# A change to a kernel

A Trainium2 kernel in raw Bass. Each change is traced through the code before it is run; then its result is given, and at the end why.

## The inputs

From the reference program:

~~~python
D_MODEL = 1024
BATCH = 1
SEQ = 512
DEPTH = 1
MIX_WIDTH = D_MODEL
HEAD_DIM = 64
N_HEADS = (MIX_WIDTH // 2) // HEAD_DIM
N_KV_HEADS = 2
ATTN_WIDTH = N_HEADS * HEAD_DIM
KV_WIDTH = N_KV_HEADS * HEAD_DIM
CONV_CH = MIX_WIDTH - ATTN_WIDTH
CONV_GROUPS = CONV_CH // HEAD_DIM
CONV_W = 31
IN_WIDTH = ATTN_WIDTH + 2 * KV_WIDTH + 2 * CONV_CH
Q_BLOCK = 128
GRID_W = 64
ROPE_THETA = 10000.0
ROPE_AXIS_DIM = HEAD_DIM // 2
N_KEYS = 128
N_EXPERTS = N_KEYS * N_KEYS
PEER_HEADS = 8
PEER_DQ = 256
PEER_TOPK = 16
TOKEN_CHUNK = 128
EPS = 1e-6
NORM_EPS = 1e-6
RWKV_HEAD = 64
RWKV_HEADS = D_MODEL // RWKV_HEAD
RWKV_DIM = RWKV_HEADS * RWKV_HEAD
DECAY_LORA = 64
ICLR_LORA = 64
GATE_LORA = 160
GN_EPS = 64e-5
RWKV_SPLIT = (RWKV_DIM, RWKV_DIM, RWKV_DIM, DECAY_LORA, ICLR_LORA, GATE_LORA)
RWKV_COLS = sum(RWKV_SPLIT)
NSA_HEAD = 64
NSA_HEADS = D_MODEL // NSA_HEAD
NSA_GROUPS = 4
NSA_HPG = NSA_HEADS // NSA_GROUPS
NSA_KV = NSA_GROUPS * NSA_HEAD
CMP_BLOCK = 32
SLC_BLOCK = 64
def setup_inputs(seed=0):
    out = dict(first_inputs(seed))
    for name, value in second_inputs(seed + 1).items():
        if name != "x":
            out[name + "_2"] = value
    return out
def setup_inputs(seed=0):
    import zlib
    import numpy as np
    out = dict(_drawn_inputs(seed))
    spreads = {}
    factors = {'q_norm_g': 7.224,
     'k_norm_g': 7.859,
     'conv_ln_b': 3.293,
     'rwkv_ln_b_2': 3.805,
     'cmp_pos_k_2': 8.0,
     'ffn_conv_b_2': 3.555}
    for name, (base, spread) in spreads.items():
        noise = np.random.default_rng([zlib.crc32(name.encode()), seed]).standard_normal(out[name].shape)
        drawn = base * np.exp(spread * noise) if base else spread * noise
        out[name] = __import__('jax').numpy.asarray(drawn.astype(out[name].dtype))
    for name, factor in factors.items():
        out[name] = (out[name] * factor).astype(out[name].dtype)
    return out
~~~

## The kernel

This version passes the check below. Parts that the changes do not touch are left out, as marked.

~~~python
import math
from contextlib import ExitStack
import numpy as np
import concourse.bass as bass
from concourse import mybir
F32 = mybir.dt.float32
BF16 = mybir.dt.bfloat16
U32 = mybir.dt.uint32
ALU = mybir.AluOpType
ACT = mybir.ActivationFunctionType
AX = mybir.AxisListType.X
P = 128
D = 1024
S = 512
NT = S // P
KD = D // P
EPS = 1e-6
HD = 64
NH, NKV = 8, 2
ATT = NH * HD
QKV = ATT + 2 * NKV * HD
CONV_CH = 512
KC = CONV_CH // P
TAPS = 31
# ... lines 25 to 28 left out
GROUP = 4
# ... lines 30 to 33 left out
DT = S - P
TCH = 32
RW_COLS = 3360
# ... lines 37 to 43 left out
NEG = -1e30
# ... lines 45 to 49 left out
COLUMN_AT = {}
_at = 0
for _name, _length in COLUMN_VECTORS:
    COLUMN_AT[_name] = _at
    _at += -(-_length // P)
CONV_AT = _at
# ... lines 56 to 68 left out
class Core:
    def __init__(self, nc, dram, ctx):
        self.nc, self.dram, self.ctx = nc, dram, ctx
        self.ps = ctx.enter_context(nc.psum_tensor("banks", [P, 8, 512], F32))
        self.sems = []
        self.kept_sems = []
    def sb(self, name, shape, dt=F32):
        return self.ctx.enter_context(self.nc.sbuf_tensor(name, shape, dt))
# ... lines 77 to 90 left out
    k.cols = k.sb("cols", [P, N_COLUMNS])
# ... lines 92 to 99 left out
    k.ones1 = k.sb("one_a_row", [P, 1])
# ... lines 101 to 128 left out
        rows, cols = self.quarters[q], slice(0, self.run.width)
# ... lines 130 to 132 left out
        rows, cols = self.quarters[q], slice(0, self.run.width)
# ... lines 134 to 141 left out
class TileNorm:
    def __init__(self, k, ctx, name, gain, banks, xn, first=None):
        def sb(part, shape):
            return ctx.enter_context(k.nc.sbuf_tensor(f"{name}_{part}", shape, F32))
        self.k, self.gain, self.banks, self.xn = k, gain, banks, xn
        self.first = first
# ... lines 148 to 167 left out
    def scale(self, dve, t):
# ... lines 169 to 173 left out
        for h in range(2):
            half = slice(h * 512, (h + 1) * 512)
# ... lines 176 to 187 left out
        bank = self.k.ps[:, self.banks(t, h), :].rearrange("p (c t) -> p c t", t=P)
# ... lines 189 to 201 left out
class BankNorm:
    def __init__(self, k, ctx, name, gain, bank, tmp, junk):
        def sb(part, shape):
            return ctx.enter_context(k.nc.sbuf_tensor(f"{name}_{part}", shape, F32))
        self.k, self.gain, self.bank, self.tmp, self.junk = k, gain, bank, tmp, junk
# ... lines 207 to 236 left out
        for h, half in enumerate(halves):
# ... lines 238 to 241 left out
        for h, half in enumerate(halves):
# ... lines 243 to 251 left out
        self.before, self.enter = before, enter
        self.rows = rows or (lambda local: KD)
        self.sums = sums or (lambda local: (0, True, True))
def stream_product(k, name, runs, slots, first=None, lead=None, tail=None, along=None, beside=None, zeroed=None,
                   split=None, landing=None, later=None):
    nc, ps = k.nc, k.ps
    own = first is None or landing is not None
    if first is None:
        first = landing or First(k, name, runs[0], slots[0])
# ... lines 261 to 474 left out
class PostBetween:
# ... lines 476 to 503 left out
    def vector(self, dve, progress, take):
        post, norm = self.post, self.norm
        def own(t):
# ... lines 507 to 560 left out
        self.k, self.norm, self.first = k, norm, first
# ... lines 562 to 605 left out
        norm, first = self.norm, self.first
# ... lines 607 to 638 left out
NQK = NH + NKV
class MixIn:
    def __init__(self, k, ctx, qkv, ag):
        def sb(name, shape):
            return ctx.enter_context(k.nc.sbuf_tensor(name, shape, F32))
        self.k, self.qkv, self.ag = k, qkv, ag
# ... lines 645 to 680 left out
    def rotate_or_gate(self, dve, c, j, bank):
# ... lines 682 to 685 left out
        t, qkv, st, sq, rope, rot = j, self.qkv, self.st, self.sq, self.rope, self.rot
# ... lines 687 to 694 left out
        for half in range(2):
# ... lines 696 to 707 left out
TENSOR_TILES = 2
DIAG_RING = 4
def mix_heads_and_conv(k, mix, ahead):
    nc, ps = k.nc, k.ps
    qkv, rot, hp, glu_done, rotated = mix.qkv, mix.rot, mix.hp, mix.glu_done, mix.rotated
    with ExitStack() as stage:
        def sb(name, shape, dt=F32):
            return stage.enter_context(nc.sbuf_tensor(name, shape, dt))
        qT = sb("q_columns", [P, 4, S])
        kT = sb("k_columns", [P, 2, S])
        negmax = sb("att_negmax", [P, NT, NH])
        rowsum = sb("att_rowsum", [P, NT, NH])
# ... lines 720 to 723 left out
        vh = sb("att_v_hi", [P, NT, NKV * HD], BF16)
# ... lines 725 to 733 left out
        tap_hi = sb("conv_w_hi", [P, TENSOR_TILES * TAPS], BF16)
        tap_lo = sb("conv_w_lo", [P, TENSOR_TILES * TAPS])
        diag = sb("conv_diagonals", [P, DIAG_RING, 2, TENSOR_TILES, P], BF16)
        taps = k.cols[:, CONV_AT:CONV_AT + TENSOR_TILES * TAPS]
        glu_high = k.sem("conv_glu_high")
# ... lines 739 to 742 left out
        qk_turned = k.sem("qk_turned")
        qk_kept = k.sem("qk_kept")
        scored = k.sem("att_scored")
# ... lines 746 to 750 left out
        v_high = k.sem("att_v_high")
# ... lines 752 to 767 left out
        with nc.Block() as block:
# ... lines 769 to 790 left out
            def _(dve):
# ... lines 792 to 805 left out
                def over_sums(t):
                    dve.wait_ge(summed, NH * (t + 1))
                    link(dve.reciprocal(inv[:, t, :], rowsum[:, t, :]))
# ... lines 809 to 811 left out
                def keep_low(u):
# ... lines 813 to 815 left out
                    dve.tensor_tensor(probTl[:, u % 2], ps[:, 2 + u % 2, :].rearrange("p (s t) -> p s t", t=P),
                                      probTh[:, u % 2], ALU.subtract).then_inc(p_low, 1)
                dve.wait_ge(glu_high, 2)
                dve.tensor_tensor(tap_lo[:], taps, tap_hi[:], ALU.subtract).then_inc(glu_low, 1)
                dve.tensor_tensor(glu[1][:], hp[:, 0:TENSOR_TILES], glu[0][:], ALU.subtract).then_inc(glu_low, 1)
                dve.wait_ge(v_high, 1)
                dve.tensor_tensor(vl[:], qkv[:, :, NQK * HD:], vh[:], ALU.subtract).then_inc(v_low, 1)
                for u, (t, h) in enumerate(units):
                    dve.wait_ge(scored, u + 1)
                    dve.tensor_reduce(negmax[:, t, h:h + 1], ps[:, u % 2, :], AX, ALU.max, negate=True).then_inc(maxed, 1)
                    if u < TAPS:
# ... lines 827 to 834 left out
                for c in range(4):
                    dve.wait_ge(att_hi, c + 1)
                    dve.tensor_tensor(k.xl[:, c, :], ps[:, c, :], k.xh[:, c, :], ALU.subtract).then_inc(att_lo, 1)
# ... lines 838 to 845 left out
                for t in range(NT):
                    dve.tensor_scalar(cv[:, t, :], ps[:, 4 + t, :], mv[:, t, 0:1], ln[:, 2, t:t + 1],
                                      ALU.subtract, ALU.mult).then_inc(conv_scaled, 1)
                for c in range(KC):
                    dve.wait_ge(conv_act, 2 * c + 2)
# ... lines 851 to 861 stand in the diff
                    if u >= 2:
                        act.wait_ge(p_turned, u - 1)
                    act.activation(prob[:, u % 2, :], ps[:, u % 2, :], ACT.Exp, bias=negmax[:, t, h:h + 1],
                                   accum_out=rowsum[:, t, h:h + 1]).then_inc(expd, 1)
# ... lines 866 to 870 left out
                def diagonals(i):
                    if i >= TAPS:
                        return
                    if i == 0:
                        act.wait_ge(glu_low, 1)
                    if i >= DIAG_RING:
                        act.wait_ge(diag_used, i - DIAG_RING + 1)
                    for j in range(TENSOR_TILES):
# ... lines 879 to 890 stand in the diff
                        exponent(u + 1)
                    keep(u)
                    diagonals(u + DIAG_RING - 1)
                    if 8 <= u < 8 + QS:
                        ahead.high(act, u - 8)
                    if u == TAPS:
                        act.wait_ge(diag_used, TAPS)
                        for j in range(TENSOR_TILES):
                            act.activation(cv[:, j, :], ps[:, 4 + j, :], ACT.Identity, bias=k.col("conv_b", j)).then_inc(tiles_kept, 1)
# ... lines 900 to 904 left out
                for c in range(KC):
                    act.wait_ge(conv_back, c + 1)
                    act.activation(silu[:, c, :], ps[:, c, :], ACT.Silu, bias=k.col("conv_ln_b", c),
                                   scale=k.col("conv_ln_g", c)).then_inc(conv_act, 1)
# ... lines 909 to 911 left out
            def _(pe):
                for t in range(NT):
                    pe.wait_ge(rotated, t + 1)
                    for c in range(6):
                        last = pe.transpose(ps[:, c, t * P:(t + 1) * P], rot[:, t, c * P:(c + 1) * P], k.ident[:])
# ... lines 917 to 923 stand in the diff
                    pe.matmul(ps[:, u % 2, :], qT[lo:lo + HD, h // 2, t * P:(t + 1) * P],
                              kT[lo:lo + HD, h // 4, :], start=True, stop=True).then_inc(scored, 1)
                def turn(u):
# ... lines 927 to 932 left out
                def weigh(u):
# ... lines 934 to 940 left out
                    for s in range(NT):
                        for n, (p, v) in enumerate(((probTh, vh), (probTh, vl), (probTl, vh))):
                            last = pe.matmul(ps[:, 6 + t % 2, h * HD:(h + 1) * HD], p[:, u % 2, s, :],
                                             v[:, s, v0:v0 + HD], start=(s == 0 and n == 0), stop=(s == NT - 1 and n == 2))
# ... lines 945 to 950 stand in the diff
                        for n, (w, x) in enumerate(((0, 0), (0, 1), (1, 0))):
# ... lines 952 to 963 stand in the diff
                weigh(NU - 1)
                pe.wait_ge(normed, NT)
                for c in range(4):
# ... lines 967 to 970 left out
                pe.wait_ge(conv_done, (KC - 1 - TENSOR_TILES) * TAPS)
                pe.wait_ge(conv_last_done, TAPS)
# ... lines 973 to 985 left out
class EarlyColumns:
    def __init__(self, k, ctx, rows):
        def sb(name, shape, dt=F32):
            return ctx.enter_context(k.nc.sbuf_tensor(name, shape, dt))
# ... lines 990 to 1015 left out
    def low(self, eng, i):
# ... lines 1017 to 1020 left out
        eng.tensor_tensor(self.ul[:, n], self.u_raw[:, i % 4], self.uh[:, n], ALU.subtract).then_inc(self.u_lo, 1)
# ... lines 1022 to 1053 left out
def pick_experts(k, pq, sel, rows, early):
    nc, ps = k.nc, k.ps
    NHH = 2 * PH
    with ExitStack() as stage:
        def sb(name, shape, dt=F32):
            return stage.enter_context(nc.sbuf_tensor(name, shape, dt))
# ... lines 1060 to 1091 left out
        with nc.Block() as block:
# ... lines 1093 to 1129 left out
            def _(act):
# ... lines 1131 to 1141 left out
                for t in range(NT):
                    for n in range(PER_TILE):
# ... lines 1144 to 1147 left out
                        if n == PER_TILE - 3:
                            act.wait_ge(shifted, t + 1)
                            act.activation(ex[:, t % 2], top[:], ACT.Exp).then_inc(expd, 1)
# ... lines 1151 to 1248 left out
class ExpertRows:
    def __init__(self, k, ctx):
        def sb(name, shape, dt=F32):
            return ctx.enter_context(k.nc.sbuf_tensor(name, shape, dt))
# ... lines 1253 to 1257 left out
        self.first = sb("first_tile_normed", [P, D])
        self.index = sb("first_tile_rows", [P, 2, PH * TOPK], U32)
# ... lines 1260 to 1273 left out
def spread_gates(k, sel, rows, early):
    nc, ps = k.nc, k.ps
# ... lines 1276 to 1284 left out
    with ExitStack() as stage:
# ... lines 1286 to 1288 left out
        first = stage.enter_context(nc.sbuf_tensor("one_hot_first", [P, 2, NB // TI, NKEYS, TI], BF16))
        second = stage.enter_context(nc.sbuf_tensor("one_hot_second", [P, 2, NB // TI, NKEYS, TI], BF16))
# ... lines 1291 to 1388 left out
def sum_pieces(d):
    at0, end, out = d * DT, (d + 1) * DT, []
    while at0 < end:
        stop = min(end, (at0 // 512 + 1) * 512)
        out.append((at0 // 512, at0 % 512, at0 - d * DT, stop - at0))
        at0 = stop
    return out
def run_experts(k, rows):
    nc, ps = k.nc, k.ps
    NG = NKEYS // GROUP
    SCORE_BANK = 6
    with ExitStack() as stage:
        def sb(name, shape, dt=F32):
            return stage.enter_context(nc.sbuf_tensor(name, shape, dt))
# ... lines 1403 to 1406 left out
        vh = sb("v_hi", [P, GROUP, D], BF16)
# ... lines 1408 to 1442 left out
        with nc.Block() as block:
# ... lines 1444 to 1486 left out
            def _(act):
# ... lines 1488 to 1490 left out
                def v_high(g, j):
# ... lines 1492 to 1609 left out
class AfterExperts:
    def __init__(self, k, ctx, norm, first, xn):
        def sb(name, shape):
            return ctx.enter_context(k.nc.sbuf_tensor(name, shape, F32))
        self.k, self.norm, self.first, self.junk = k, norm, first, xn
# ... lines 1615 to 1627 left out
    def add(self, dve, t):
        for h in range(2):
            n = 2 * (t - 1) + h
            half = slice(h * 512, (h + 1) * 512)
# ... lines 1632 to 1645 left out
    def scale(self, dve, t):
# ... lines 1647 to 1685 left out
        norm, first = self.norm, self.first
# ... lines 1687 to 1740 left out
class GateParts:
    RAW = 3
    def __init__(self, k, ctx, count):
        def sb(name, shape, dt=F32):
            return ctx.enter_context(k.nc.sbuf_tensor(name, shape, dt))
# ... lines 1746 to 1754 left out
    def load(self, sp, p):
        if p >= self.RAW:
            sp.wait_ge(self.w_low, p - self.RAW + 1)
        c, half = divmod(p, 2)
        first = RW_COLS + NSA_COLS + half * D + c * P
# ... lines 1760 to 1765 left out
    def low(self, pool, p):
        pool.wait_ge(self.w_high, p + 1)
        pool.tensor_tensor(self.parts[:, p % 2, 1], self.raw[:, p % self.RAW], self.parts[:, p % 2, 0],
                           ALU.subtract).then_inc(self.w_low, 1)
# ... lines 1770 to 1779 left out
def block_one(k):
    nc = k.nc
    with ExitStack() as stage:
        qkv = stage.enter_context(nc.sbuf_tensor("qkv_tokens", [P, NT, QKV], F32))
# ... lines 1784 to 1833 left out
E_HALF = math.exp(-0.5)
RZ = -(-RW_COLS // P)
# ... lines 1836 to 1839 left out
def rwkv_names():
# ... lines 1841 to 1847 left out
    return {
        "first": {
            "scalar": ["kk", "kk2", "swj", "rate", "kp", "root", "-", "factors", "dec1", "dec2", "dec0"],
            "vector": ["-", "clamped", "inverted", "wide", "unit", "-", "sums", "rated", "bt", "at"],
            "tensor": ["decay_in", "rate_in", "norm", "spread"],
            "gpsimd": ["kp", "rk", "ones_rk", "kt"],
        },
        "rest": {
            "scalar": ["gate", "tok0", "tok1", "tok2"],
            "vector": ["bonus", "factors"] + halves,
# ... lines 1858 to 1881 left out
class RwkvSteps:
    def __init__(self, eng, engine, sems):
        self.eng, self.engine, self.sems = eng, engine, sems
# ... lines 1885 to 1887 left out
    def done(self, part, ins, name="-", hold=False):
# ... lines 1889 to 1892 left out
        if hold:
            self.eng.wait_ge(self.sems[part, self.engine], len(names) * self.tile[part] + self.n[part])
    def wait(self, part, engine, j, name):
        if j >= 0:
            names = RW_NAMES[part][engine]
            self.eng.wait_ge(self.sems[part, engine], len(names) * j + names.index(name) + 1)
# ... lines 1899 to 1904 stand in the diff
    return [p for p in range(2 * KD) if before < NM * (p + 1) <= before + DENSE_AT[slot]]
def branches_finished(slot):
    before = sum(LAST_PASSES[:slot])
    return [2 * KD + q for q in range(KD) if before < NM * (q + 1) <= before + LAST_PASSES[slot]]
class RwkvTables:
    def __init__(self, k, ctx):
        def sb(name, shape, dt=F32):
            return ctx.enter_context(k.nc.sbuf_tensor(name, shape, dt))
# ... lines 1913 to 1922 left out
def rwkv_heads(k, low_z, oh, ol, tables, shared, nsa_out, ahead, gates_kept):
    nc, ps = k.nc, k.ps
    NCH = S // P
    M = 2 * NCH
    HALF = P // 2
    BETWEEN, CHAIN, SMALL, GATES = 0, 6, 7, 5
    with ExitStack() as stage:
        def sb(name, shape, dt=F32):
            return stage.enter_context(nc.sbuf_tensor(name, shape, dt))
        ones_h, tri, pair = tables.ones_h, tables.tri, tables.pair
        ones = sb("scan_ones", [P, P])
# ... lines 1934 to 1938 left out
        swj, ratej, kk, kp, kk2, cs, cr, rk = [shared[:, n, :] for n in range(8)]
        dec0, dec1, dec2 = cr, swj, cs
        x_room = k.x[:].rearrange("p t d -> p (t d)")
        bt = sb("b_dec", [P, S])
# ... lines 1943 to 1968 left out
        early_raw = sb("branch_w_raw", [P, KD, P])
        raws = [early_raw[:], in_masked[:, 0], in_masked[:, 1]]
        def by_chunk(t):
# ... lines 1972 to 1977 stand in the diff
            return 2 * slot
        def bank_x(h, slot):
            return 1 + 2 * h + (1 - slot)
# ... lines 1981 to 2016 left out
        with nc.Block() as block:
# ... lines 2018 to 2086 left out
            def _(pool):
# ... lines 2088 to 2102 left out
                def keys(j):
                    steps.begin("first", j)
                    pool.wait_ge(z_landed[j % 2], 48 * (j // 2 + 1))
                    steps.wait("first", "scalar", j, "kp")
                    steps.done("first", pool.tensor_tensor(kp, kp, z2[:, j % 2, 1, :], ALU.mult), "kp", hold=True)
                    steps.wait("rest", "tensor", j - 1, "bonus")
                    steps.done("first", pool.tensor_tensor(rk, z2[:, j % 2, 0, :], kp, ALU.mult), "rk")
                    if j == 0:
                        pool.wait_ge(loaded, 64)
                    steps.done("first", pool.tensor_scalar(ones_rk[:], ones_h[:], vec("rwkv_r_k_2", j), None, ALU.mult), "ones_rk")
                def decayed_keys(j):
                    steps.wait("first", "scalar", j, "dec2")
                    steps.wait("rest", "tensor", j - 1, "gram2")
                    steps.done("first", pool.tensor_tensor(kt[:], kp, dec2, ALU.mult), "kt")
                def decayed_receptance(i):
                    steps.begin("rest", i)
                    steps.wait("first", "scalar", i, "dec0")
# ... lines 2120 to 2124 left out
                def branch_low(q):
                    pool.wait_ge(w_high, q + 1)
                    pool.tensor_tensor(parts[:, (2 * KD + q) % 3, 1], raws[q % 3], parts[:, (2 * KD + q) % 3, 0],
                                       ALU.subtract).then_inc(w_low, 1)
# ... lines 2129 to 2153 left out
            def _(dve):
# ... lines 2155 to 2161 left out
                def first(*a, **kw):
                    steps.done("first", *a, **kw)
# ... lines 2164 to 2168 left out
                    steps.done("finish", *a, **kw)
                def scan(j):
                    steps.begin("first", j)
# ... lines 2172 to 2178 stand in the diff
                    first(dve.tensor_scalar(nrm[:, 1, :], nrm[:, 0, :], 1e-12, None, ALU.max), "clamped", hold=True)
                    first(dve.reciprocal(nrm[:, 1, :], nrm[:, 1, :]), "inverted", hold=True)
                    first(dve.tensor_copy(wide[:].rearrange("p c h e -> p (c h) e"),
                                          nrm[:, 1, :].unsqueeze(2).to_broadcast([P, M, HD])), "wide")
                def unit_keys_and_sums(j):
                    steps.wait("first", "tensor", j, "spread")
                    first(dve.tensor_tensor(kk, kk, ps[:, SMALL, :], ALU.mult), "unit", hold=True)
                    steps.wait("rest", "gpsimd", j - 1, "rt")
# ... lines 2187 to 2200 stand in the diff
                    first(dve.tensor_tensor(at2[:, j % 2, :], kk, dec1, ALU.mult), "at")
                def bonus(j):
                    steps.begin("rest", j)
                    steps.wait("rest", "tensor", j, "bonus")
                    dve.wait_ge(z_landed[j % 2], 48 * (j // 2 + 1))
                    rest(dve.tensor_tensor(bon3[:, j % 3, :], ps[:, SMALL, :], z2[:, j % 2, 2, :], ALU.mult), "bonus")
                def factors(j):
                    steps.wait("first", "scalar", j, "factors")
                    fac = fac3[:, j % 3]
                    rest(dve.tensor_tensor(fac[:, 2, 0:NCH], fac[:, 0, 0:NCH], fac[:, 1, 1:NCH + 1], ALU.mult), "factors")
                def gram(j, g):
# ... lines 2212 to 2215 left out
                    for h, bank in ((1, BETWEEN), (0, SMALL)):
                        rest(dve.copy_predicated(G2[j % 2][:, g, h * NCH:(h + 1) * NCH], mask, by_chunk(ps[:, bank, :])),
                             f"gram{g}{'ab'[h]}")
                def low_of_gram(i):
                    steps.begin("invert", i)
                    for h in range(2):
                        steps.wait("invert", "scalar", i, f"lt{h}")
                        invert(dve.tensor_tensor(LT[:, h, 1], by_chunk(ps[:, bank_xt(h, i % 2), :]), LT[:, h, 0], ALU.subtract),
                               f"lt{h}", hold=h == 1)
# ... lines 2225 to 2241 left out
                def first_low(i):
                    for h in range(2):
                        steps.wait("invert", "scalar", i, f"x0{h}")
                        invert(dve.tensor_tensor(W3[:, h, 1, 1], by_chunk(ps[:, bank_x(h, i % 2), :]), W3[:, h, 0, 1], ALU.subtract),
# ... lines 2246 to 2259 left out
                def chain(j, part):
# ... lines 2261 to 2266 left out
                    if what == 2 and c + 1 < NCH:
                        steps.wait("chain", "tensor", j, f"y{c}")
                        fac = fac3[:, j % 3, 2]
                        if c >= 1:
                            steps.wait("chain", "scalar", j, f"decayed{c}")
                        for h in range(2):
                            own = slice(h * HD, (h + 1) * HD)
                            new, sums = st[own, (c + 1) % 2, own], ps[own, CHAIN, 2 * P + h * HD:2 * P + (h + 1) * HD]
# ... lines 2275 to 2296 left out
                def affine(j):
                    steps.wait("finish", "tensor", j, "y_turned")
                    steps.wait("finish", "scalar", j - 1, "out_hi")
                    end(dve.tensor_scalar(o[:], ps[:, SMALL, :], vec("rwkv_ln_w_2", j), vec("rwkv_ln_b_2", j), ALU.mult, ALU.add),
                        hold=True)
# ... lines 2302 to 2383 left out
                def normed_chunk(c):
# ... lines 2385 to 2392 left out
                    end_last(dve.tensor_tensor(yc8[:, two], y8[:, two], gn[:, 1, two].unsqueeze(2).to_broadcast([P, 2, HD]), ALU.subtract),
                             f"centred{c}")
                    steps.wait("last", "scalar", 0, f"squares{c}")
                    end_last(dve.tensor_reduce(gn[:, 2, two], ysq[:].rearrange("p c (h e) -> p (c h) e", e=HD)[:, two], AX, ALU.add),
                             hold=True)
                    end_last(dve.tensor_scalar(gn[:, 3, two], gn[:, 2, two], 1.0 / HD, GN_EPS, ALU.mult, ALU.add), f"variance{c}")
                    steps.wait("last", "scalar", 0, f"gn_root{c}")
                    end_last(dve.reciprocal(gn[:, 5, two], gn[:, 4, two]), hold=True)
                    end_last(dve.tensor_tensor(yc8[:, two], yc8[:, two], gn[:, 5, two].unsqueeze(2).to_broadcast([P, 2, HD]), ALU.mult),
                             f"normed{c}")
                def out_chunk(c):
# ... lines 2404 to 2407 left out
                    end_last(dve.tensor_scalar(o[:, cols], ps[:, SMALL, cols], vec("rwkv_ln_w_2", j), vec("rwkv_ln_b_2", j), ALU.mult, ALU.add),
                             hold=True)
                    end_last(dve.tensor_tensor(o[:, cols], o[:, cols], bon3[:, j % 3, cols], ALU.add), hold=True)
# ... lines 2411 to 2414 left out
                    end_last(dve.tensor_tensor(ol[:, j, cols], o[:, cols], oh[:, j, cols], ALU.subtract), f"out_lo{c}", hold=c == NCH - 1)
# ... lines 2416 to 2425 left out
            def _(act):
                steps = RwkvSteps(act, "scalar", sems)
                act.wait_ge(low_landed, 16 * (RZ - 3 * KD))
                act.activation(low_z[0:64, 0, :], low_z[0:64, 0, :], ACT.Tanh)
                act.activation(low_z[:, 1, :], low_z[:, 1, :], ACT.Sigmoid)
                act.activation(low_z[0:32, 2, :], low_z[0:32, 2, :], ACT.Sigmoid).then_inc(squashed, 1)
                def first(*a):
                    steps.done("first", *a)
# ... lines 2434 to 2437 left out
                def keys(j):
                    steps.begin("first", j)
                    act.wait_ge(z_landed[j % 2], 48 * (j // 2 + 1))
                    steps.wait("first", "vector", j - 1, "at")
                    first(act.activation(kk, z2[:, j % 2, 1, :], ACT.Copy, scale=vec("rwkv_k_k_2", j)), "kk")
# ... lines 2443 to 2456 stand in the diff
                    first(act.activation(nrm[:, 0, :], ps[:, SMALL, 0:M], ACT.Sqrt), "root")
                def factors(j):
# ... lines 2459 to 2471 stand in the diff
                    steps.wait("finish", "vector", j - 3, "out")
                    rest(act.copy(gate3[:, j % 3, :], ps[:, SMALL, :]), "gate")
                def tokens(j, m):
                    steps.wait("rest", "tensor", j, f"turned{m}")
                    steps.wait("chain", "tensor", j - 2, f"y{NCH - 1}")
                    rest(act.copy(tok2[:, j % 2, m], by_chunk(ps[:, SMALL, :])), f"tok{m}")
                def high_of_gram(i):
                    steps.begin("invert", i)
                    for h in range(2):
                        steps.wait("invert", "tensor", i, f"lt{h}")
                        invert(act.copy(LT[:, h, 0], by_chunk(ps[:, bank_xt(h, i % 2), :])), f"lt{h}")
                def first_high(i):
                    for h in range(2):
                        steps.wait("invert", "tensor", i, f"x0{h}")
                        invert(act.copy(W3[:, h, 0, 1], by_chunk(ps[:, bank_x(h, i % 2), :])), f"x0{h}")
# ... lines 2487 to 2499 left out
                def chain(j, part):
# ... lines 2501 to 2509 left out
                    if what == 2:
                        if c + 1 < NCH:
                            steps.wait("chain", "vector", j, f"state{c + 1}")
                        if 1 <= c + 1 < NCH - 1:
                            steps.done("chain", act.activation(std[:], st[:, (c + 1) % 2, :], ACT.Copy,
                                                               scale=fac3[:, j % 3, 2, c + 1:c + 2]), f"decayed{c + 1}")
# ... lines 2516 to 2639 left out
                def first(*a):
                    steps.done("first", *a)
# ... lines 2642 to 2917 left out
class RwkvIn:
# ... lines 2919 to 2930 left out
    def more_room(self, ctx):
        def sb(name, shape):
            return ctx.enter_context(self.k.nc.sbuf_tensor(name, shape, F32))
# ... lines 2934 to 2943 left out
        cols = self.width(p)
# ... lines 2945 to 2953 left out
        cols = slice(0, self.width(p))
        act.copy(self.wh[:, p % 2, :, cols], self.raw[p % 3][:, :, cols]).then_inc(self.w_high, 1)
    def low(self, pool, p):
        pool.wait_ge(self.w_high, p + 1)
        cols = slice(0, self.width(p))
        pool.tensor_tensor(self.wl[:, p % 2, :, cols], self.raw[p % 3][:, :, cols], self.wh[:, p % 2, :, cols],
                           ALU.subtract).then_inc(self.w_low, 1)
# ... lines 2961 to 2974 left out
    def move(self, act, p):
# ... lines 2976 to 2982 left out
        act.activation(self.shifted_z[rows, p % 2, 1:], self.k.ps[rows, self.bank(p), :], ACT.Copy,
                       scale=self.k.cols[rows, mu + p:mu + p + 1]).then_inc(self.moved, 1)
# ... lines 2985 to 2992 left out
class CompressWeights:
# ... lines 2994 to 2999 left out
    def load(self, k, sp):
# ... lines 3001 to 3003 left out
        for n, name in enumerate(("cmp_w2_k", "cmp_w2_v")):
            for half in range(2):
                sp.dma_start(self.w2[:, n, half, :], k.dram[name]).then_inc(self.loaded, 16)
def nsa_projection(k, ctx, q, ckv, ks, kw, v, gl, cw, ri, ob):
# ... lines 3008 to 3027 left out
    def take_keys(dve, c, j, bank):
# ... lines 3029 to 3037 left out
        for g in range(2):
            own = slice(g * HD, (g + 1) * HD)
# ... lines 3040 to 3057 left out
    first = First(k, "nsa_in", runs[0], k.slot0)
# ... lines 3059 to 3075 left out
class Alibi:
    def __init__(self, k, ctx):
        self.dist = ctx.enter_context(k.nc.sbuf_tensor("distance", [P, S], F32))
        self.bias = ctx.enter_context(k.nc.sbuf_tensor("alibi", [P, 2, S], F32))
# ... lines 3080 to 3084 left out
def nsa_compress(k, ckv, kc, vblk, cw, ri, tables):
    nc, ps = k.nc, k.ps
# ... lines 3087 to 3089 left out
    ka = COLUMN_AT["rwkv_k_a_2"]
    with ExitStack() as stage:
        def sb(name, shape):
            return stage.enter_context(nc.sbuf_tensor(name, shape, F32))
        bias = sb("cmp_bias", [P, 2])
# ... lines 3095 to 3097 left out
        cleared, emptied, summed, biased, hidden, spread, second, lessened = [
            k.sem(f"cmp_{s}") for s in ("cleared", "emptied", "summed", "biased", "hidden", "spread", "second", "lessened")]
        with nc.Block() as block:
# ... lines 3101 to 3140 left out
                    m = pe.matmul(ps[:, 7, g * HD:(g + 1) * HD], hid4[:, g].rearrange("p a n -> p (a n)"), w2[:, 1, 0, :],
                                  start=True, stop=True)
                m.then_inc(second, 1)
                ri.dense(pe, 3 * KD)
# ... lines 3145 to 3152 stand in the diff
                ri.mix(dve, 0)
                dve.wait_ge(summed, 2)
                dve.tensor_copy(bias[:, 1:2], ps[:, 5, 0:1]).then_inc(biased, 1)
                dve.wait_ge(hidden, 2)
# ... lines 3157 to 3161 left out
                halves = [(slice(half * HD, (half + 1) * HD), half) for half in range(2)]
                both = ps[:, 6, 0:P].rearrange("p (g n) -> p g n", g=NSA_G)
                for own, half in halves:
                    dve.tensor_copy(kc[0][own, :, half, :], both[own]).then_inc(kept_high, 1)
                dve.wait_ge(kept_high, 2)
                for own, half in halves:
                    dve.tensor_tensor(kc[1][own, :, half, :], both[own], kc[0][own, :, half, :], ALU.subtract)
# ... lines 3169 to 3176 left out
            def _(act):
                def gelu(n):
                    act.wait_ge(biased, n + 1)
                    act.activation(hid[:, n, :, 0:N_CMP], ps[:, n, 0:NSA_G * N_CMP].rearrange("p (g n) -> p g n", g=NSA_G),
                                   ACT.Gelu_apprx_tanh, bias=bias[:, n:n + 1]).then_inc(hidden, 1)
# ... lines 3182 to 3191 left out
def nsa_compressed_attention(k, q, kc, vblk, gl, gates, ob, ri, tables, alibi):
    nc, ps = k.nc, k.ps
    H = NSA_HEADS
    with ExitStack() as stage:
        def sb(name, shape):
            return stage.enter_context(nc.sbuf_tensor(name, shape, F32))
# ... lines 3198 to 3206 left out
        with nc.Block() as block:
# ... lines 3208 to 3251 left out
            def _(dve):
# ... lines 3253 to 3259 left out
                for t in range(NT):
# ... lines 3261 to 3266 left out
                    dve.tensor_tensor(sc[:, s], sc[:, s], st[:, 0, :].unsqueeze(2).to_broadcast([P, H, 32]),
                                      ALU.subtract).then_inc(shifted, 1)
# ... lines 3269 to 3285 left out
            def _(act):
                act.activation(gates[:], gl[:], ACT.Sigmoid).then_inc(gated, 1)
                for t in range(NT):
# ... lines 3289 to 3291 left out
                    act.activation(ex[:, t % 2], sc[:, t % 2], ACT.Exp).then_inc(expd, 1)
# ... lines 3293 to 3300 left out
def nsa_causal_and_rwkv_in(k, q, ks, kw, v, gates, ob, ri, ali):
    nc, ps = k.nc, k.ps
    H = NSA_HEADS
    units = [(h, t, b) for h in range(H) for t in range(NT) for b in range(2)]
    NU, HU = len(units), 2 * NT
# ... lines 3306 to 3311 left out
    with ExitStack() as stage:
        def sb(name, shape, dt=F32):
            return stage.enter_context(nc.sbuf_tensor(name, shape, dt))
        bias = ali.bias
# ... lines 3316 to 3323 left out
        both = sb("nsa_both", [P, NT, HD])
# ... lines 3325 to 3329 left out
        with nc.Block() as block:
# ... lines 3331 to 3348 left out
            def _(pe):
                def score(u):
# ... lines 3351 to 3353 left out
                    kk = ks if b == 0 else kw
# ... lines 3355 to 3366 left out
                def weigh(u):
# ... lines 3368 to 3372 left out
                    at0 = HD * (u % HU)
# ... lines 3374 to 3391 left out
            def _(act):
                def exponent(u):
# ... lines 3394 to 3399 left out
                    act.activation(prob[:, u % 2, 0:keys(t)], sc[:, u % 3, 0:keys(t)], ACT.Exp, bias=mx[:, u % 3, 0:1],
                                   scale=-1.0, accum_out=tot[:, h % 2, u % HU:u % HU + 1]).then_inc(expd, 1)
# ... lines 3402 to 3423 left out
            def _(dve):
# ... lines 3425 to 3452 left out
                def keep_low(u):
# ... lines 3454 to 3457 left out
                    dve.tensor_tensor(pTl[:, u % 3, 0:t + 1, :], ps[:, 2 + u % 2, 0:keys(t)].rearrange("p (s t) -> p s t", t=P),
                                      pTh[:, u % 3, 0:t + 1, :], ALU.subtract).then_inc(kept_low, 1)
# ... lines 3460 to 3474 left out
def nsa_out_to_parts(k, ob, hi, lo):
    nc, ps = k.nc, k.ps
    turned, high, low, stored = [k.sem(f"nsa_out_{s}") for s in ("turned", "high", "low", "stored")]
    with nc.Block() as block:
# ... lines 3479 to 3497 left out
        def _(dve):
            for d in range(KD):
                dve.wait_ge(high, d + 1)
                dve.tensor_tensor(lo[:, d, :], ps[:, d, :], hi[:, d, :], ALU.subtract).then_inc(low, 1)
class Branches:
# ... lines 3503 to 3507 left out
    def load(self, sp):
        kept = self.k.dram["gate_logits"]
        for n in range(KD // 2):
            own = slice(2 * n, 2 * n + 2)
            sp.dma_start(self.sig[:, own], kept[0:2 * KD].rearrange("(c g) p s -> p c g s", g=2)[:, own]).then_inc(self.landed[n], 16)
            sp.dma_start(self.other[:, own], kept[2 * KD:].rearrange("c p s -> p c s")[:, own]).then_inc(self.landed[n], 16)
# ... lines 3514 to 3519 left out
    def take(self, dve, local, j, bank):
# ... lines 3521 to 3525 left out
        own, theirs = self.sig[:, n, 0, :], self.other[:, n, :]
# ... lines 3527 to 3531 left out
class FeedForward:
# ... lines 3533 to 3549 left out
    def take(self, dve, c, j, bank):
# ... lines 3551 to 3557 left out
        def vec(at0, width):
            return k.cols[:, tile * width + at0:tile * width + at0 + 1]
# ... lines 3560 to 3565 left out
        ins = dve.scalar_tensor_tensor(acc[:, j, :], zin[:, j, 0:S], vec(FCONV_AT, 3), acc[:, j, :], ALU.mult, ALU.add)
# ... lines 3567 to 3576 left out
def branches_to_end(k, ahead, gates_kept):
    with ExitStack() as stage:
        def sb(name, shape, dt=F32):
            return stage.enter_context(k.nc.sbuf_tensor(name, shape, dt))
# ... lines 3581 to 3627 left out
        runs = [branch_run(k, take=branches.take, helper=branches.squash, helper_waits=branches.squash_waits),
# ... lines 3629 to 3631 left out
                Chunks(6, 512, False, down_source, acts=(ph, pl), before=products_ready, rows=down_rows,
                       sums=lambda local: (KD * (local // 2), local < 2, local >= 4))]
        stream_product(k, "late", runs, slots, beside=gates_in, later=rows_in, zeroed=pads, tail=StoreTail(k, last), landing=ahead)
def block_two(k):
    with ExitStack() as mixing:
# ... lines 3637 to 3643 stand in the diff
            ks = [sb(f"nsa_ks_{part}", [P, 2, NSA_G, S], BF16, stage) for part in ("hi", "lo")]
            kw = [sb(f"nsa_kw_{part}", [P, 2, NSA_G, S], BF16, stage) for part in ("hi", "lo")]
            v = [sb(f"nsa_v_{part}", [P, NT, S], BF16, stage) for part in ("hi", "lo")]
            gl = sb("nsa_gate_logits", [P, NT, 48], F32, stage)
# ... lines 3648 to 3665 left out
        with ExitStack() as stage:
            low_z = sb("z_low_rank", [P, RZ - 3 * KD, S], F32, stage)
# ... lines 3668 to 3680 left out
def second_tables():
# ... lines 3682 to 3698 left out
    bias = -slopes[None, :, None] * (t.astype(np.float32)[:, None, None] - mid[None, None, :])
    bias = np.where(ok[:, None, :], bias, np.float32(NEG)).astype(np.float32)
# ... lines 3701 to 3717 left out
    cols = [columns_of(f[n]) for n, _ in COLUMN_VECTORS]
# ... lines 3719 to 3774 left out
~~~

## The check

Each version is built for the chip and then run in the instruction-level simulator with its race detector on. The run must end, and the outputs must be finite and agree with the reference within bounds. A version can fail by a data race, a semaphore race, a deadlock, NaN or inf, wrong values, a read of memory that it has not written, or a refusal by the build. The simulator fills memory that was never written with NaN and refuses most reads of bytes that still belong to an earlier tile.

## Change 1, to the kernel above

~~~diff
--- before.py
+++ after.py
@@ -851,11 +851,6 @@
                     dve.tensor_tensor(k.xl[:, 4 + c, :], silu[:, c, :], k.xh[:, 4 + c, :], ALU.subtract)
             @block.scalar
             def _(act):
-                act.wait_ge(qk_turned, 1)
-                for c in range(4):
-                    act.activation(qT[:, c, :], ps[:, c, :], ACT.Copy, scale=HD ** -0.5).then_inc(qk_kept, 1)
-                for c in range(2):
-                    act.copy(kT[:, c, :], ps[:, 4 + c, :]).then_inc(qk_kept, 1)
                 def exponent(u):
                     t, h = units[u]
                     act.wait_ge(maxed, u + 1)
@@ -879,12 +874,20 @@
                         n = j * TAPS + i
                         act.activation(diag[:, i % DIAG_RING, 0, j, :], k.ident[:], ACT.Copy, scale=taps[:, n:n + 1]).then_inc(diag_made, 1)
                         act.activation(diag[:, i % DIAG_RING, 1, j, :], k.ident[:], ACT.Copy, scale=tap_lo[:, n:n + 1]).then_inc(diag_made, 1)
+                act.copy(tap_hi[:], taps).then_inc(glu_high, 1)
+                act.copy(vh[:], qkv[:, :, NQK * HD:]).then_inc(v_high, 1)
+                act.activation(rowsum[:, 0, 0:1], k.ones1[:], ACT.Exp)
                 act.wait_ge(glu_done, KC)
-                act.copy(tap_hi[:], taps).then_inc(glu_high, 1)
                 act.copy(glu[0][:], hp[:, 0:TENSOR_TILES]).then_inc(glu_high, 1)
-                act.copy(vh[:], qkv[:, :, NQK * HD:]).then_inc(v_high, 1)
+                diagonals(0)
+                act.wait_ge(qk_turned, 1)
+                for c in range(2):
+                    act.copy(kT[:, c, :], ps[:, 4 + c, :]).then_inc(qk_kept, 1)
+                for c in range(4):
+                    act.activation(qT[:, c, :], ps[:, c, :], ACT.Copy, scale=HD ** -0.5).then_inc(qk_kept, 1)
+                diagonals(1)
                 exponent(0)
-                for i in range(DIAG_RING - 1):
+                for i in range(2, DIAG_RING - 1):
                     diagonals(i)
                 for u in range(NU):
                     if u + 1 < NU:
@@ -917,7 +920,7 @@
                 last.then_inc(qk_turned, 1)
                 def score(u):
                     t, h = units[u]
-                    pe.wait_ge(qk_kept, 6)
+                    pe.wait_ge(qk_kept, 3 + h // 2 if t == 0 else 6)
                     if u >= 2:
                         pe.wait_ge(expd, u - 1)
                     lo = HD * (h % 2)
@@ -945,6 +948,7 @@
                     last.then_inc(summed, 1)
                 def conv(i):
                     if i == 0:
+                        pe.wait_ge(qk_kept, 2)
                         pe.wait_ge(glu_low, 2)
                     pe.wait_ge(diag_made, 2 * TENSOR_TILES * (i + 1))
                     for j in range(TENSOR_TILES):
@@ -952,12 +956,13 @@
                             last = pe.matmul(ps[:, 4 + j, :], diag[:, i % DIAG_RING, w, j, :], glu[x][:, j, i:i + S],
                                              start=i == 0 and n == 0, stop=i == TAPS - 1 and n == 2)
                     last.then_inc(diag_used, 1)
+                conv(0)
                 score(0)
                 for u in range(NU):
                     if u + 1 < NU:
                         score(u + 1)
-                    if u < TAPS:
-                        conv(u)
+                    if u + 1 < TAPS:
+                        conv(u + 1)
                     turn(u)
                     if u >= 1:
                         weigh(u - 1)
@@ -1899,6 +1904,7 @@
 DENSE_BEGIN = 48
 DENSE_AT = [6] + [3] * 12
 LAST_PASSES = [13] * 12 + [28, 8]
+HALVED = ("rwkv_k_a_2", "rwkv_w0_2", "rwkv_a0_2")
 NM = 3 * KD
 def gates_finished(i, slot):
     before = DENSE_BEGIN + sum(DENSE_AT) * i + sum(DENSE_AT[:slot])
@@ -1972,6 +1978,9 @@
             return t.rearrange("p (c t) -> p c t", t=P)
         def vec(name, j):
             return k.cols[:, COLUMN_AT[name] + j:COLUMN_AT[name] + j + 1]
+        def half(name, j):
+            at0 = RZ + KD + KD * HALVED.index(name) + j
+            return k.one_less[:, at0:at0 + 1]
         def blocks(t, b, odd):
             return t.rearrange("p m (n two b) -> p m n two b", two=2, b=b)[:, :, :, odd, :]
         def xt_at(slot):
@@ -2172,7 +2181,7 @@
                     steps.wait("first", "scalar", j, "swj")
                     steps.wait("first", "gpsimd", j - 1, "kt")
                     for c in range(NCH):
-                        ins = dve.tensor_tensor_scan(by_chunk(cs)[:, c, :], ones[:], swj[:, c * P:(c + 1) * P], 0.0, ALU.mult, ALU.add)
+                        ins = dve.tensor_tensor_scan(by_chunk(cs)[:, c, :], ones[:], swj[:, c * P:(c + 1) * P], 0.0, ALU.add, ALU.add)
                     first(ins)
                 def norms(j):
                     steps.wait("first", "scalar", j, "root")
@@ -2187,14 +2196,14 @@
                     cs3 = by_chunk(cs)
                     first(dve.tensor_tensor(by_chunk(cr), cs3, cs3[:, :, P // 2 - 1:P // 2].to_broadcast([P, NCH, P]), ALU.subtract),
                           hold=True)
-                    first(dve.tensor_tensor(swj, cr, swj, ALU.subtract), "sums")
+                    first(dve.scalar_tensor_tensor(swj, cr, -1.0, swj, ALU.add, ALU.subtract), "sums")
                 def rated_keys(j):
                     steps.wait("first", "scalar", j, "rate")
-                    first(dve.scalar_tensor_tensor(ratej, kk, -1.0, ratej, ALU.mult, ALU.mult), "rated", hold=True)
+                    first(dve.scalar_tensor_tensor(ratej, ratej, 1.0, kk, ALU.add, ALU.mult), "rated", hold=True)
                 def decayed_b(j):
                     steps.wait("first", "scalar", j, "dec2")
                     steps.wait("rest", "tensor", j - 1, "gram1")
-                    first(dve.tensor_tensor(bt[:], ratej, dec2, ALU.mult), "bt")
+                    first(dve.scalar_tensor_tensor(bt[:], ratej, -0.5, dec2, ALU.mult, ALU.mult), "bt")
                 def decayed_a(j):
                     steps.wait("first", "scalar", j, "dec1")
                     steps.wait("chain", "tensor", j - 2, f"rhs{NCH - 1}")
@@ -2443,14 +2452,14 @@
                     first(act.activation(kk2, z2[:, j % 2, 1, :], ACT.Square, scale=vec("rwkv_k_k_2", j)), "kk2")
                 def decay_in(j):
                     steps.wait("first", "tensor", j, "decay_in")
-                    first(act.activation(swj, ps[:, SMALL, :], ACT.Sigmoid, bias=vec("rwkv_w0_2", j)), "swj")
+                    first(act.activation(swj, ps[:, SMALL, :], ACT.Tanh, bias=half("rwkv_w0_2", j), scale=0.5), "swj")
                 def rate(j):
                     steps.wait("first", "tensor", j, "rate_in")
-                    first(act.activation(ratej, ps[:, SMALL, :], ACT.Sigmoid, bias=vec("rwkv_a0_2", j)), "rate")
+                    first(act.activation(ratej, ps[:, SMALL, :], ACT.Tanh, bias=half("rwkv_a0_2", j), scale=0.5), "rate")
                 def key_factor(j):
                     steps.wait("first", "scalar", j, "rate")
                     steps.wait("first", "gpsimd", j - 1, "kt")
-                    first(act.activation(kp, ratej, ACT.Identity, bias=k.one_less[:, RZ + j:RZ + j + 1], scale=vec("rwkv_k_a_2", j)),
+                    first(act.activation(kp, ratej, ACT.Identity, bias=k.one_less[:, RZ + j:RZ + j + 1], scale=half("rwkv_k_a_2", j)),
                           "kp")
                 def root(j):
                     steps.wait("first", "tensor", j, "norm")
@@ -2459,13 +2468,13 @@
                     steps.wait("first", "vector", j, "sums")
                     steps.wait("chain", "vector", j - 3, f"state{NCH - 1}")
                     fac = fac3[:, j % 3]
-                    first(act.activation(fac[:, 0, 0:NCH], by_chunk(cr)[:, :, P - 1], ACT.Exp, scale=-E_HALF))
-                    first(act.activation(fac[:, 1, 0:NCH], by_chunk(cs)[:, :, P // 2 - 1], ACT.Exp, scale=-E_HALF), "factors")
+                    first(act.activation(fac[:, 0, 0:NCH], by_chunk(cr)[:, :, P - 1], ACT.Exp, scale=-0.5 * E_HALF))
+                    first(act.activation(fac[:, 1, 0:NCH], by_chunk(cs)[:, :, P // 2 - 1], ACT.Exp, scale=-0.5 * E_HALF), "factors")
                 def decays(j):
                     steps.wait("first", "scalar", j, "factors")
-                    first(act.activation(dec1, swj, ACT.Exp, scale=-E_HALF), "dec1")
-                    first(act.activation(dec2, cr, ACT.Exp, scale=E_HALF), "dec2")
-                    first(act.activation(dec0, cr, ACT.Exp, scale=-E_HALF), "dec0")
+                    first(act.activation(dec1, swj, ACT.Exp, scale=-0.5 * E_HALF), "dec1")
+                    first(act.activation(dec2, cr, ACT.Exp, scale=0.5 * E_HALF), "dec2")
+                    first(act.activation(dec0, cr, ACT.Exp, scale=-0.5 * E_HALF), "dec0")
                 def gate(j):
                     steps.begin("rest", j)
                     steps.wait("rest", "tensor", j, "gate")
@@ -3145,8 +3154,11 @@
             @block.vector
             def _(dve):
                 dve.tensor_scalar(k.one_less[:, 0:RZ], k.cols[:, mu:mu + RZ], -1.0, 1.0, ALU.mult, ALU.add)
-                dve.tensor_scalar(k.one_less[:, RZ:RZ + KD], k.cols[:, ka:ka + KD], -1.0, 1.0, ALU.mult,
-                                  ALU.add).then_inc(lessened, 1)
+                dve.tensor_scalar(k.one_less[:, RZ:RZ + KD], k.cols[:, ka:ka + KD], -0.5, 1.0, ALU.mult, ALU.add)
+                for n, name in enumerate(HALVED):
+                    at0, own = RZ + KD + KD * n, COLUMN_AT[name]
+                    ins = dve.tensor_scalar(k.one_less[:, at0:at0 + KD], k.cols[:, own:own + KD], 0.5, None, ALU.mult)
+                ins.then_inc(lessened, 1)
                 dve.wait_ge(summed, 1)
                 dve.tensor_copy(bias[:, 0:1], ps[:, 4, 0:1]).then_inc(biased, 1)
                 dve.wait_ge(lessened, 1)
@@ -3637,7 +3649,7 @@
         def sb(name, shape, dt=F32, stage=mixing):
             return stage.enter_context(k.nc.sbuf_tensor(name, shape, dt))
         oah, oal, room = k.oah, k.oal, k.room
-        k.one_less = sb("one_less", [P, RZ + KD])
+        k.one_less = sb("one_less", [P, RZ + 4 * KD])
         with ExitStack() as stage:
             ob = sb("nsa_out", [P, NT, D], F32, stage)
             q = [sb(f"nsa_q_{part}", [P, KD, S], BF16, stage) for part in ("hi", "lo")]
~~~

### Trace

1. The diff, hunk by hunk.
- 851: the ScalarE wait on `qk_turned` and the six `qT`/`kT` copies (banks 0-5, `qk_kept`) leave the head of the block.
- 879: the `tap_hi` and `vh` copies move ahead of `wait_ge(glu_done, KC)`; an Exp from `k.ones1` into `rowsum[:, 0, 0:1]` is added; `diagonals(0)`, the `kT` copies, the `qT` copies and `diagonals(1)` precede `exponent(0)`.
- 917: `score` waits `qk_kept >= 3 + h // 2` for t = 0.
- 945, 952: `conv(0)` waits `qk_kept >= 2` and runs before `score(0)`; the loop runs `conv(u + 1)`; banks 4, 5.
- 1899, 1972: `HALVED` and `half()`, columns of `k.one_less`.
- 2172 to 2459: Sigmoid becomes Tanh, with changed scan, sums, rate and Exp scales.
- 3145, 3637: four VectorE writes to `k.one_less`, widened to `RZ + 4 * KD`.

2. `qk_kept` counts. The `kT` copies give 1, 2; `qT[:, c]` gives 3 + c. `score(u)` reads `qT[.., h // 2, ..]` and `kT[.., h // 4, :]`. For t = 0: h = 0 waits 3, h = 2 waits 4, h = 7 waits 6; each covers its own `qT` chunk and both `kT` chunks. `conv(0)` writes banks 4 and 5 with `start=True` after count 2, when both `kT` copies have finished reading them. The total stays 6.

3. Score banks against the pending `qT` copies. The transposes fill `ps[:, c, ...]` for c = 0..5, and the copy of `qT[:, c]` reads bank c. `score(u)` writes bank `u % 2`. The definition of `units` is left out; `summed >= NH * (t + 1)` fits t as the outer index, so u = 0..7 are (0, h). `score(0)` waits 3: bank 0 has been read, so its overwrite is ordered. `score(1)` is (t = 0, h = 1) and waits `3 + 1 // 2 = 3`; the `expd` wait applies only for `u >= 2`. It writes bank 1. The copy `act.activation(qT[:, 1, :], ps[:, 1, :], ...)` is the increment that gives 4.

4. Does anything else place `score(1)` after that copy? The TensorE order is the transposes, `conv(0)`, `score(0)`, then at u = 0 `score(1)`. `conv(0)` waits `qk_kept >= 2`, `glu_low >= 2` and `diag_made >= 2 * TENSOR_TILES * 1 = 4`. Those four increments come from `diagonals(0)`, issued before `act.wait_ge(qk_turned, 1)`. `glu_low` comes from VectorE after `glu_high >= 2`, also earlier. The first wait that implies the `qT[:, 1]` copy is `diag_made >= 8` in `conv(1)`, and `conv(1)` is issued after `score(1)`. All lines of `score` are printed, between the diff and the listing. The old `qk_kept >= 6` covered this bank; the new count tracks the operand and ignores the destination. So the TensorE write of bank 1 and the ScalarE read of bank 1 have no order. The Trainium skill, "PSUM — Partial Sum Buffer", states that two engines on one bank and quadrant at once raise a collision error and that the colliding reader mostly gets wrong data. If the matmul wins outright, `qT[:, 1]` holds scores in place of the heads 2 and 3 queries.

5. Banks 2 and 3. The VectorE line in `keep_low` reads `ps[:, 2 + u % 2, :]`, the output of `turn(u)`, whose body is left out. `turn(0)` is issued after `conv(1)`, which waits `diag_made >= 8`; increments 5 to 8 come from `diagonals(1)`, behind all four `qT` copies on ScalarE. The waits inside `turn` cannot be read, but the chain through `conv(1)` places the writes late enough.

6. The added Exp. It writes `rowsum[:, 0, 0:1]`, which `exponent(0)` later writes through `accum_out`. It carries no increment of its own. Later ScalarE instructions do increment (`glu_high`, `qk_kept`), and `exponent(0)` waits `maxed >= 1`, which follows `scored >= 1` and so `qk_kept >= 3`. That chain returns through later instructions of the same engine. `k.ones1` is allocated near line 99; its writer is left out. The accumulator write to `rowsum` existed before, with no earlier write to `rowsum` itself, and that version passed with values that agree with the reference, which implies it replaces the old value. A minor doubt at most.

7. Moved copies. `tap_hi` reads `k.cols`, a long-lived table. `vh` reads `qkv[:, :, NQK * HD:]` with no wait in front now; earlier it stood behind `qk_turned` and `glu_done`. The writer of `qkv` belongs to `MixIn`, in lines left out, outside this block; whether the block start orders it is not decidable from the printed lines. `glu_high` still reaches 2 from the same two copies.

8. Liveness. ScalarE: `glu_high` 2, then VectorE gives `glu_low` 1 and 2, `diagonals(0)` proceeds, `qk_turned` depends only on `rotated`. `conv(0)` gets 2, 2 and 4. Diagonals 0, 1, 2 precede the loop (`range(2, 3)` gives 2), and iteration u makes `diagonals(u + 3)`, waiting `diag_used >= u` from u = 1. TensorE at iteration u needs diagonal u + 1: u = 2 needs diagonal 3, made at ScalarE iteration 0. At u = 29 `conv(30)` is the last, so `diag_used` ends at 31 = TAPS. No cycle appears.

9. Decay algebra. With T = tanh((x + w0)/2), sigmoid = (1 + T)/2; `scale=0.5` with the halved bias gives T. The scan with add, add accumulates 1 + T = 2·sigmoid, so `cs` and `cr` double. `(cr - 1) - T = cr - 2·sigmoid` doubles the old `swj`. Every Exp scale is halved. These agree.

10. Rate algebra. Old `kp = a·ka + 1 - ka`; with a = (1 + T)/2 this is `T·ka/2 + 1 - ka/2`, matching scale `half("rwkv_k_a_2")` and the `-0.5, 1.0` bias. `(T + 1)·kk = 2a·kk`, and `-0.5` in `bt` restores `-a·kk·dec2`.

11. `k.one_less` layout. RZ = ceil(3360/128) = 27, KD = 8, width 59. Writes land at 35, 43, 51, each 8 wide, ending at 59; `half` reads 35 + 8n + j. The four writes are disjoint and `lessened` moves to the last. Growth is 96 bytes per partition.

12. Weighing. The algebra, counts and liveness hold, so the run reaches the attention block of the first layer. The unordered pair of steps 3 and 4 exists on every schedule and comes early; the doubts of steps 6 and 7 would be of the same kind. The forecast is a data race on PSUM bank 1 between `score(1)` and the `qT[:, 1]` copy.

Verdict before the run: it fails with a data race (chance of passing: 6 in 100).

### Result

The version failed with a data race.

~~~text
PsumBankConflict: PSUM bank conflict (core 0): PE WRITE(banks) and the earlier Activation READ(banks) both use PSUM bank 1, partitions 0-31, and nothing orders them: the earlier instruction is Activation instruction #53 and engine PE is only synchronized with Activation instructions through #52.
Prior Instruction I-1229 : ACT Activation out=[dt.float32@q_columns_set+512:[[2048, 128], [1, 512]]] in=[dt.float32@banks_set+512:[[4096, 128], [1, 512]], 0, 0.125, 0] func=ActivationFunctionType.Copy  update:S[qk_kept]++1
Current Instruction I-1646 :  PE Matmult wait:S[qk_kept]>=3 out=[dt.float32@banks_set+512:[[4096, 128], [1, 512]]] in=[dt.float32@k_columns_set+65536:[[1024, 64], [1, 512]], dt.float32@q_columns_set+131072:[[2048, 64], [1, 128]]] start_tensor_calc=True stop_tensor_calc=True tile_size=(64, 128) tile_position=(64, 0)  update:S[att_scored]++1
~~~

## Trying a fix

Steps 3 and 4 found this: I-1646 is `score(1)`, waiting `qk_kept` >= 3 before writing bank 1; I-1229, instruction #53, is the `qT[:, 1, :]` copy that gives 4. The count must cover the destination bank `u % 2` besides the operand; 4 suffices, so the early start survives.

~~~diff
--- before.py
+++ after.py
@@ -921,5 +921,5 @@
                 def score(u):
                     t, h = units[u]
-                    pe.wait_ge(qk_kept, 3 + h // 2 if t == 0 else 6)
+                    pe.wait_ge(qk_kept, 3 + max(h // 2, u % 2) if t == 0 else 6)
                     if u >= 2:
                         pe.wait_ge(expd, u - 1)
~~~

With `units` likely running over heads first, `score(1)` now waits 4, while the other counts stay 3, 4, 4, 5, 5, 6, 6. The four `qT` copies wait for nothing that `score` supplies, so no cycle arises. Banks 4 and 5 are covered by 2, and banks 2 and 3 likely through `conv(1)`. What remains is a fault later in the run that this one hid, perhaps in the rewritten decay and rate code, whose algebra holds. Chance of passing: 88 in 100.

The patched version passed the check.

The run confirms that one more count for `score(1)` clears the bank 1 conflict and that no later fault shows in the simulator; the patched version was not run on a chip. It is a cure, which gives up only the start of that matmul beside the copy it raced; the rest of the change stays. The order of `units` and the body of `turn` were guessed at from left-out lines, marked as likely. The run tests no other hunk alone.

## Why change 1 failed

A matmul needs order against other engines on two sides: its operands must be written, and the last ScalarE or VectorE access to its destination bank and quadrant must be done. The Trainium skill, "PSUM — Partial Sum Buffer", gives the second: two engines on one bank and quadrant must be ordered by a semaphore, whatever bytes they touch. Before the change, `pe.wait_ge(qk_kept, 6)` gave both. A chip is exposed too (not run): by that page an overlap raises a collision error and the reader mostly gets wrong data.

The trace in hindsight. Steps 3 and 4 decided it and hold. Step 3 inferred the left-out `units`; `tile_position=(64, 0)` in the message fits h = 1. Steps 1 and 11 count four VectorE writes to `k.one_less`; with the unchanged write to columns `0:RZ` there are five, still disjoint. Step 5 rested on the left-out `turn`, step 6 on the unseen writer of `k.ones1`, step 7 on the unseen writer of `qkv`. The patched version keeps the added Exp and the moved `vh` copy, so the simulator accepts both, and it accepts the algebra of steps 9 and 10.

To carry over. When a full-count wait before a matmul is relaxed to a per-operand count, check that the new count, or another wait that TensorE passes before the matmul, still covers the last ScalarE or VectorE access to the PSUM bank the matmul writes, above all on the first trips, where a guard such as `u >= 2` skips the ring wait.
